# A change to a kernel

A Trainium2 kernel in raw Bass. Each change is traced through the code before it is run; then its result is given, and at the end why.

## The inputs

From the reference program:

~~~python
D_MODEL = 1024
BATCH = 1
SEQ = 256
DEPTH = 2
N_A_LAYERS = (DEPTH + 1) // 2
N_B_LAYERS = DEPTH // 2
N_DENSE = (DEPTH + 1) // 2
N_MOE = DEPTH // 2
MLA_HEADS = 8
QK_NOPE = 128
QK_ROPE = 64
V_HEAD = 128
Q_LORA = 384
KV_LORA = 256
ROPE_THETA = 10000.0
Q_BLOCK = 128
SWA_HEADS = 16
SWA_KV_HEADS = 2
SWA_HEAD_DIM = 64
WINDOW = 128
BLOCK = 128
REL_BUCKETS = 32
REL_MAX_DIST = 128
D_FF = 2816
N_EXPERTS = 8
TOP_K = 2
D_FF_EXPERT = 3584
EPS = 1e-6
NEG_INF = -1e30
kernel_name = "yoco_mla_swa_sink_t5_moe_trunk"
_drawn_inputs = setup_inputs
def setup_inputs(seed: int = 0) -> dict:
    key = jax.random.key(seed)
    ks = iter(jax.random.split(key, 40))
    f32 = jnp.float32
    def w(shape, fan_in):
        return jax.random.normal(next(ks), shape, f32) * (fan_in ** -0.5)
    def gain(shape):
        return 1.0 + 0.1 * jax.random.normal(next(ks), shape, f32)
    def small(shape, s=0.02):
        return s * jax.random.normal(next(ks), shape, f32)
    x = jax.random.normal(next(ks), (BATCH, SEQ, D_MODEL), f32)
    offset = jax.random.randint(next(ks), (BATCH, 1), 0, 1024, dtype=jnp.int32)
    positions = (offset + jnp.arange(SEQ, dtype=jnp.int32)[None, :]).astype(jnp.int32)
    kvw = SWA_KV_HEADS * SWA_HEAD_DIM
    return {
        "x": x,
        "positions": positions,
        "mla_w_in": w((N_A_LAYERS, D_MODEL, Q_LORA + KV_LORA + QK_ROPE), D_MODEL),
        "mla_g_q": gain((N_A_LAYERS, Q_LORA)),
        "mla_g_kv": gain((N_A_LAYERS, KV_LORA)),
        "mla_w_uq": w((N_A_LAYERS, Q_LORA, MLA_HEADS * (QK_NOPE + QK_ROPE)), Q_LORA),
        "mla_w_ukv": w((N_A_LAYERS, KV_LORA, MLA_HEADS * (QK_NOPE + V_HEAD)), KV_LORA),
        "mla_w_o": w((N_A_LAYERS, MLA_HEADS * V_HEAD, D_MODEL), MLA_HEADS * V_HEAD),
        "kv_g": gain((D_MODEL,)),
        "kv_w": w((D_MODEL, 2 * kvw), D_MODEL),
        "kv_b": small((2 * kvw,)),
        "swa_w_q": w((N_B_LAYERS, D_MODEL, SWA_HEADS * SWA_HEAD_DIM), D_MODEL),
        "swa_b_q": small((N_B_LAYERS, SWA_HEADS * SWA_HEAD_DIM)),
        "swa_sinks": small((N_B_LAYERS, SWA_HEADS), 0.5),
        "swa_w_o": w((N_B_LAYERS, SWA_HEADS * SWA_HEAD_DIM, D_MODEL), SWA_HEADS * SWA_HEAD_DIM),
        "swa_b_o": small((N_B_LAYERS, D_MODEL)),
        "rel_bias": small((REL_BUCKETS, SWA_HEADS), 0.5),
        "g_attn": gain((DEPTH, D_MODEL)),
        "g_ffn": gain((DEPTH, D_MODEL)),
        "ffn_w_gate": w((N_DENSE, D_MODEL, D_FF), D_MODEL),
        "ffn_w_up": w((N_DENSE, D_MODEL, D_FF), D_MODEL),
        "ffn_w_down": w((N_DENSE, D_FF, D_MODEL), D_FF),
        "moe_w_router": w((N_MOE, D_MODEL, N_EXPERTS), D_MODEL),
        "moe_w_gate": w((N_MOE, N_EXPERTS, D_MODEL, D_FF_EXPERT), D_MODEL),
        "moe_w_up": w((N_MOE, N_EXPERTS, D_MODEL, D_FF_EXPERT), D_MODEL),
        "moe_w_down": w((N_MOE, N_EXPERTS, D_FF_EXPERT, D_MODEL), D_FF_EXPERT),
        "g_final": gain((D_MODEL,)),
    }
def setup_inputs(seed=0):
    import zlib
    import numpy as np
    out = dict(_drawn_inputs(seed))
    spreads = {}
    factors = {'swa_b_q': 5.837, 'swa_sinks': 7.107}
    for name, (base, spread) in spreads.items():
        noise = np.random.default_rng([zlib.crc32(name.encode()), seed]).standard_normal(out[name].shape)
        drawn = base * np.exp(spread * noise) if base else spread * noise
        out[name] = __import__('jax').numpy.asarray(drawn.astype(out[name].dtype))
    for name, factor in factors.items():
        out[name] = (out[name] * factor).astype(out[name].dtype)
    return out
~~~

## The kernel

This version passes the check below. Parts that the changes do not touch are left out, as marked.

~~~python
from contextlib import ExitStack
import numpy as np
import concourse.bass as bass
from concourse import mybir
ALU = mybir.AluOpType
ACT = mybir.ActivationFunctionType
AX = mybir.AxisListType
F32 = mybir.dt.float32
F32R = mybir.dt.float32r
BF16 = mybir.dt.bfloat16
I32 = mybir.dt.int32
U32 = mybir.dt.uint32
P = 128
D = 1024
KD = D // P
S = 256
TT = S // P
# ... lines 18 to 31 left out
NE, DFE = 8, 3584
HALF_F = DFE // 2
CH = HALF_F // 4
TILES = HALF_F // P
GROUPS = ((0, 5), (5, 10), (10, TILES))
SLOTS = 96
NARROW = 64
REST = SLOTS - NARROW
SWEEPS = -(-S // SLOTS)
ITEMS_MAX = NE * SWEEPS
# ... lines 42 to 46 left out
FIRST_AT = 12
C_ID, C_TRI, C_ONE, C_MLA, C_WIN, C_IOTA = 0, 128, 256, 384, 768, 1024
C_E8 = C_IOTA + SLOTS
# ... lines 50 to 56 stand in the diff
MAGIC = 1.5 * 2.0 ** 23
TWO_PI = 2 * np.pi
C1 = float(np.float32(6.28125))
C2 = float(np.float32(np.round((TWO_PI - 6.28125) * 2 ** 20) / 2 ** 20))
C3 = float(np.float32(TWO_PI - 6.28125 - np.round((TWO_PI - 6.28125) * 2 ** 20) / 2 ** 20))
PI_LO = float(np.nextafter(np.float32(np.pi), np.float32(0)))
def constants():
    c = np.zeros((P, C_N), np.float32)
    r = np.arange(P)
    c[:, C_ID:C_ID + P] = np.eye(P)
    c[:, C_TRI:C_TRI + P] = r[:, None] < r[None, :]
    c[:, C_ONE:C_ONE + P] = 1.0
    causal = np.where(r[None, :] <= r[:, None], 0.0, NEG)
    c[:, C_MLA:C_MLA + P] = causal
    c[:, C_MLA + 2 * P:C_MLA + 3 * P] = causal
    c[:, C_WIN:C_WIN + P] = np.where(r[:, None] + P - r[None, :] < WINDOW, 0.0, NEG)
    c[:, C_WIN + P:C_WIN + 2 * P] = causal
    c[:, C_IOTA:C_IOTA + SLOTS] = np.arange(SLOTS)
    c[:, C_E8:C_E8 + NE] = np.arange(NE)
    exact = BUCKETS // 2
    log = [int(np.ceil(exact * 8.0 ** (j / 16) - 1e-9)) for j in range(1, BUCKETS - exact)]
    thr = [-1e9] + list(range(1, exact + 1)) + log
# ... lines 79 to 84 stand in the diff
        self.consts_loaded = sem("consts_loaded")
        self.x_loaded0 = sem("x_loaded0")
        self.x_loaded1 = sem("x_loaded1")
        self.smalls_loaded = sem("smalls_loaded")
        self.biasrows_loaded = sem("biasrows_loaded")
        self.rel_loaded = sem("rel_loaded")
# ... lines 91 to 103 left out
        self.ssq_ready = sem("ssq_ready")
        self.ms_ready = sem("ms_ready")
        self.rstd_ready = sem("rstd_ready")
        self.xn_ready = sem("xn_ready")
# ... lines 108 to 173 left out
        self.swo_mm = sem("swo_mm")
# ... lines 175 to 188 left out
        self.hh_ready = sem("hh_ready")
        self.tr_mm = sem("tr_mm")
        self.hhT_ready = sem("hhT_ready")
        self.down_mm = sem("down_mm")
# ... lines 193 to 198 stand in the diff
        self.xgT_ready_a = sem("xgT_ready_a")
        self.xgT_ready_v = sem("xgT_ready_v")
        self.selg_ready = sem("selg_ready")
# ... lines 202 to 204 left out
        self.h_added = sem("h_added")
def build(nc, x, positions, w_in, g_q, g_kv, w_uq, w_ukv, w_o, kv_g, kv_w, kv_b, swa_w_q, swa_b_q,
          swa_sinks, swa_w_o, swa_b_o, rel_bias, g_attn, g_ffn, f_gate, f_up, f_down, w_router,
          e_gate, e_up, e_down, g_final, consts, out):
    with ExitStack() as ctx:
        at = {}
        def sb(name, shape, dt=F32):
            t = ctx.enter_context(nc.sbuf_tensor(name, shape, dt))
            at[name] = nc.sbuf_base - 4 * int(np.prod(shape[1:]))
            return t
        def over(name, shape, under, columns):
            return nc.alloc_sbuf_tensor_at(name, shape, F32R, offset=at[under] + 4 * columns)
        ps = ctx.enter_context(nc.psum_tensor("ps", [P, 8, 512], F32))
        s = Semaphores(lambda name: ctx.enter_context(nc.semaphore(name)))
        slot_landed = [s.slot0, s.slot1, s.slot2, s.slot3, s.slot4, s.slot5, s.slot6]
        ring = sb("ring", [P, RING, SLOT])
        h = sb("h", [P, TT, D])
        xn = sb("xn", [P, TT, D])
        xT = sb("xT", [P, KD, S])
        xT2 = sb("xT2", [P, KD, S])
        arena = sb("arena", [P, 12288])
        cst = sb("cst", [P, C_N])
        vecs = sb("vecs", [V_N, P])
        vecT = sb("vecT", [P, V_N])
# ... lines 229 to 235 stand in the diff
        n_items = sb("n_items", [P, 2], I32)
        wide = sb("wide", [P, ITEMS_MAX], I32)
        order = sb("order", [P, NE], I32)
        place_of = sb("place_of", [P, 8, NE])
        place_of2 = sb("place_of2", [P, 8, NE])
        slots = sb("slots", [P, TT, ITEMS_MAX + 1])
        gates = sb("gates", [P, TT, ITEMS_MAX + 1])
        rt = sb("rt", [P, TT, 72])
        ridx = sb("ridx", [P, TT, 8], U32)
        ident = cst[:, C_ID:C_ID + P]
        def gcol(base, k):
            return vecT[:, base + k:base + k + 1]
        used = [0]
        def carve(n, pattern=None, **dims):
            v = arena[:, used[0]:used[0] + n]
            used[0] += n
            return v.rearrange(pattern, **dims) if pattern else v
        cq = carve(TT * QL, "p (t n) -> p t n", t=TT)
        ckv = carve(TT * KVL, "p (t n) -> p t n", t=TT)
        cqT = carve(3 * S, "p (k n) -> p k n", k=3)
        ckvT = carve(2 * S, "p (k n) -> p k n", k=2)
        qT = carve(MH * S, "p (k n) -> p k n", k=MH)
        qr = carve(TT * MH * ROPE, "p (t n) -> p t n", t=TT)
        qrT = carve(4 * S, "p (k n) -> p k n", k=4)
        krT = carve(S)
        kr = carve(TT * P, "p (t n) -> p t n", t=TT)
        probs = carve(MH * 3 * P, "p (k n) -> p k n", k=MH)
        pT = carve(2 * 3 * P, "p (k n) -> p k n", k=2)
        cosn = carve(TT * 2 * HALF, "p (t n) -> p t n", t=TT)
        ang = carve(6 * TT * HALF, "p (a t n) -> p a t n", a=6, t=TT)
        rtmp = carve(2 * MH * HALF, "p (a n) -> p a n", a=2)
        mstat = carve(MH * 8, "p (k n) -> p k n", k=MH)
        QK_BANK = (2, 3, 6, 7, 6, 7, 6, 7)
        kT = xn[:].rearrange("p t n -> p (t n)").rearrange("p (k n) -> p k n", k=MH)
        v_rows = xT[:].rearrange("p k n -> p (k n)").rearrange("p (t n) -> p t n", t=TT)
# ... lines 271 to 274 left out
        xT_hi = over("xT_hi", [P, KD, S], "xT", 0)
# ... lines 276 to 278 left out
        fhh = carve(2 * FC, "p (a n) -> p a n", a=2)
        fsg = carve(2 * FC, "p (a n) -> p a n", a=2)
        BIAS0 = used[0]
        bias0 = carve(AH * P, "p (k n) -> p k n", k=AH)
        bias1 = carve(AH * S, "p (k n) -> p k n", k=AH)
        onehot = sb("onehot", [P, 2, 3, P], BF16)
        assert used[0] <= 12288
        posq_i = sb("posq_i", [P, S], I32)
        posq = sb("posq", [P, S])
        posk_i = sb("posk_i", [P, 96], I32)
        posk = sb("posk", [P, 96])
        tabs_h = sb("tabs_h", [P, 2, 64])
        tabs = sb("tabs", [P, 64])
        tab_parts = sb("tab_parts", [P, 3, 64], BF16)
# ... lines 293 to 297 left out
        GATHER_BANK, DOWN_BANK = 4, 6
        Q_BANK = (0, 5, 5, 5)
        SCORE_BANK, SOUT_BANK = (2, 3, 4, 7), 6
        def head_at(n):
            return 4 * (n // 4) + (0, 2, 1, 3)[n % 4]
        sqT = carve(G * S, "p (k n) -> p k n", k=G)
# ... lines 304 to 310 stand in the diff
        soT = xT2
        bo_row = xn[:, 0, :]
        used[0] = 0
        sel = carve(TT * SLOTS, "p (t n) -> p t n", t=TT)
        selg = carve(TT * SLOTS, "p (t n) -> p t n", t=TT)
        sgt = carve(TT * P, "p (t n) -> p t n", t=TT)
        xgT = carve(KD * SLOTS, "p (k n) -> p k n", k=KD)
        hh = carve(HALF_F)
        sg = carve(2 * CH, "p (a n) -> p a n", a=2)
        hhT = carve(2 * TILES * SLOTS, "p (a j n) -> p a j n", a=2, j=TILES)
        ysb = carve(D)
        gfin = xT2[:].rearrange("p k n -> p (k n)")[:, 0:D]
# ... lines 323 to 450 left out
        def _(sp):
# ... lines 452 to 466 left out
            sp.dma_start(cst[:], consts).then_inc(s.consts_loaded, 16)
# ... lines 468 to 514 left out
            with sp.Fori(1, NE) as i:
                load_item(i, sp.value_load(order[0:1, bass.ds(i, 1)], min_val=0, max_val=NE - 1), False)
            items = sp.value_load(n_items[0:1, 0:1], min_val=NE, max_val=ITEMS_MAX)
            for sweep in range(1, SWEEPS):
                with sp.If(items > sweep * NE):
                    with sp.Fori(0, NE) as e:
                        load_item(e + sweep * NE, sp.value_load(order[0:1, bass.ds(e, 1)], min_val=0, max_val=NE - 1), False)
                with sp.Else():
                    sp.nop()
            sp.wait_ge(s.out_stored, 32)
        @block.gpsimd
        def _(pool):
# ... lines 527 to 533 stand in the diff
                more.append((posk_i[32 * kk:32 * kk + 32, 0:64], positions[0:1, 64 * kk:64 * kk + 64].to_broadcast([32, 64])))
                more.append((posk_i[32 * kk:32 * kk + 32, 64:96], positions[0:1, 32 * kk:32 * kk + 32].to_broadcast([32, 32])))
            done = [0]
            def rstd(dst, src, n=1):
                done[0] += 1
                pool.wait_ge(s.ms_ready, done[0])
                nc.gpsimd.tensor_tensor(stat[:, dst:dst + n], stat[:, src:src + n], cst[:, C_MH:C_MH + n], ALU.pow).then_inc(s.rstd_ready, 1)
# ... lines 541 to 551 left out
            for kk in range(4):
                c = slice(AH * kk, AH * kk + AH)
                pool.dma_start(tabs_h[32 * kk:32 * kk + 32, 0, c], rel_bias).then_inc(s.rel_loaded, 16)
                pool.dma_start(tabs_h[32 * kk + 1:32 * kk + 32, 1, c], rel_bias[0:31, :]).then_inc(s.rel_loaded, 16)
            rstd_rows()
# ... lines 557 to 567 stand in the diff
            pool.wait_ge(s.ahead_loaded, 32)
            pool.wait_ge(s.gu_read, 2)
            for n, m in enumerate(AHEAD):
# ... lines 571 to 573 left out
        def _(act):
            def squares(t):
                act.activation(xn[:, t, :], h[:, t, :], ACT.Square, accum_out=stat[:, t:t + 1]).then_inc(s.ssq_ready, 1)
            act.wait_ge(s.x_loaded0, 16)
            squares(0)
            act.wait_ge(s.x_loaded1, 16)
            squares(1)
            act.wait_ge(s.vecT_mm, 1)
            act.copy(vecT[:], ps[:, 0, 0:V_N]).then_inc(s.vecT_ready, 1)
# ... lines 583 to 585 left out
            for t in range(TT):
                act.wait_ge(s.latq_mm, t + 1)
                act.activation(cq[:, t, :], ps[:, 4 + t, 0:QL], ACT.Square, accum_out=stat[:, t:t + 1]).then_inc(s.ssq_ready, 1)
            for t in range(TT):
                act.wait_ge(s.latkv_mm, t + 1)
                act.activation(ckv[:, t, :], ps[:, 6 + t, 0:KVL], ACT.Square, accum_out=stat[:, 6 + t:7 + t]).then_inc(s.ssq_ready, 1)
            for u in range(8):
                if u == 2:
                    act.wait_ge(s.cT_mm, 2)
                    for k in range(2):
                        act.activation(ckvT[:, k, :], ps[:, 0, k * S:(k + 1) * S], ACT.Copy, scale=gcol(V_GKV, k)).then_inc(s.ckvT_ready, 1)
                    act.wait_ge(s.cT_mm, 3)
                    act.copy(krT, ps[:, 1, 0:S]).then_inc(s.krT_ready, 1)
                act.wait_ge(s.qk_mm, u + 1)
                dst = qT if u < 4 else kT
                act.copy(dst[:, 2 * (u % 4):2 * (u % 4) + 2, :], ps[:, QK_BANK[u], :].rearrange("p (k n) -> p k n", k=2)).then_inc(s.qk_ready, 1)
            for n in range(4):
                t, half = n // 2, n % 2
                act.wait_ge(s.ukv_v_mm, n + 1)
                act.copy(v_rows[:, t, half * 512:(half + 1) * 512], ps[:, n, :]).then_inc(s.v_ready, 1)
            for i in range(MH + 1):
                if i < MH:
                    act.wait_ge(s.negmax_ready, 2 * i + 2)
                    st = mstat[:, i, :]
                    act.activation(probs[:, i, 0:P], probs[:, i, 0:P], ACT.Exp, scale=MLA_SCALE, bias=st[:, 2:3],
                                   accum_out=st[:, 4:5]).then_inc(s.exp_ready, 1)
                    act.activation(probs[:, i, P:3 * P], probs[:, i, P:3 * P], ACT.Exp, scale=MLA_SCALE, bias=st[:, 3:4],
                                   accum_out=st[:, 5:6]).then_inc(s.exp_ready, 1)
                if i >= 1:
# ... lines 615 to 617 left out
                    act.copy(pT[:, (i - 1) % 2, :], ps[:, 4 + (i - 1) % 2, 0:3 * P]).then_inc(s.pT_ready, 1)
            def w_hi_part(q):
# ... lines 620 to 623 left out
                act.copy(hi, w).then_inc(s.whi_ready, 1)
            w_hi_part(0)
            w_hi_part(1)
            for t in range(TT):
                act.wait_ge(s.h_attn0, 2 * t + 2)
                squares(t)
                for b in range(2):
                    act.wait_ge(s.xg_ready, 2 * t + b + 1)
                    act.copy(xT_hi[:, 4 * b:4 * b + 4, t * P:(t + 1) * P], x_gained(t, b)).then_inc(s.xhi_ready, 1)
            for q in range(2, NU + 2):
# ... lines 634 to 643 left out
                for c, t in rows_T_of(q - 2):
# ... lines 645 to 647 left out
                    act.copy(hidden_T_place(fhhT_hi, c, t), hidden_T_bank(c, t)).then_inc(s.fhhT_hi_ready, 1)
# ... lines 649 to 652 left out
            act.activation(skT, ps[:, 4, 0:S], ACT.Identity, bias=gcol(V_KVB, 0)).then_inc(s.kT_ready, 1)
            for t in range(TT):
                act.wait_ge(s.sv_mm, t + 1)
                act.copy(sv[:, t, :], ps[:, 7 if t == 0 else 5, 0:P]).then_inc(s.sv_ready, 1)
            def sq_evac(u):
                act.wait_ge(s.sq_mm, u + 1)
                for j in range(2):
                    g = 2 * u + j
                    act.activation(sqT[:, g, :], ps[:, Q_BANK[u], j * S:(j + 1) * S], ACT.Identity, bias=gcol(V_BQ, g)).then_inc(s.sq_ready, 1)
            def sexp(i):
# ... lines 663 to 665 left out
                act.activation(bias0[:, i, :], bias0[:, i, :], ACT.Exp, bias=sstat[:, 1, 0, i:i + 1],
                               accum_out=sstat[:, 4, 0, i:i + 1]).then_inc(s.sexp_ready, 1)
                act.activation(bias1[:, i, :], bias1[:, i, :], ACT.Exp, bias=sstat[:, 1, 1, i:i + 1],
                               accum_out=sstat[:, 4, 1, i:i + 1]).then_inc(s.sexp_ready, 1)
            def spT_evac(n):
# ... lines 671 to 673 left out
                act.copy(spT[:, n % 4, :], ps[:, n % 2, 0:3 * P]).then_inc(s.spT_ready, 1)
            def swa_out(p):
                v = p % 2
                act.wait_ge(s.spv_mm, p + 1)
                act.copy(soT[:, 4 * v + p // 2, :], ps[:, SOUT_BANK, 0:S]).then_inc(s.soT_ready, 1)
# ... lines 679 to 705 left out
            spT_evac(14)
            spT_evac(15)
            swa_out(6)
# ... lines 709 to 715 stand in the diff
                c, a = n % 4, n % 2
                act.wait_ge(s.gu_mm, i * 8 + (n + 2))
                act.wait_ge(s.hh_ready, i * 8 + max(n - 1, 0) + 1)
# ... lines 719 to 723 left out
                act.activation(sg[64:SLOTS, a, :], ps[SLOTS:P, c, 0:CH], ACT.Silu).then_inc(s.sg_ready, 1)
            def hhT_evac(i, half, n, narrow):
                act.wait_ge(s.tr_mm, i * 6 + (3 * half + n + 2))
                m = NARROW if narrow else SLOTS
                j0, j1 = GROUPS[n]
                src = ps[:, T_BANK[half][n], 0:(j1 - j0) * SLOTS].rearrange("p (j n) -> p j n", j=j1 - j0)
                act.copy(hhT[:, half, j0:j1, 0:m], src[:, :, 0:m]).then_inc(s.hhT_ready, 1)
            act.sem_inc(s.sg_ready, 1)
# ... lines 732 to 741 stand in the diff
                act.wait_ge(s.sgt_mm, i + 2)
                act.copy(sgt[0:SLOTS].rearrange("p t n -> p (t n)"), ps[0:SLOTS, 7, 0:S]).then_inc(s.sgt_ready, 1)
                for half in range(2):
                    for c in range(4):
                        silu_part(i, 4 * half + c, narrow)
# ... lines 747 to 753 stand in the diff
                    return
                act.copy(ysb[NARROW:SLOTS, 512:1024], ps[SLOTS:P, DOWN_BANK, :]).then_inc(s.act_chain, 1)
                act.copy(ysb[0:SLOTS, 0:512], ps[0:SLOTS, DOWN_BANK, :]).then_inc(s.y_ready_a, 1)
            with act.Fori(0, items) as i:
                many = act.value_load(wide[0:1, bass.ds(i, 1)], min_val=0, max_val=1)
# ... lines 759 to 762 left out
            for t in range(TT):
                act.wait_ge(s.h_added, items * 4 + (2 * t + 3))
                act.activation(xT[:].rearrange("p k n -> p (k n)")[:, t * D:(t + 1) * D], h[:, t, :], ACT.Square,
                               accum_out=stat[:, t:t + 1]).then_inc(s.ssq_ready, 1)
            orow = out[0].rearrange("(t p) d -> t p d", p=P)
            for t in range(TT):
                act.wait_ge(s.xn_ready, 9 + t)
                act.dma_start(orow[t], xn[:, t, :]).then_inc(s.out_stored, 16)
        @block.tensor
        def _(pe):
            def rows_to_T(n, t, off):
                pe.wait_ge(s.xn_ready, 2 * n + t + 1)
                for k in range(KD):
                    mm = pe.transpose(ps[:, off + 2 * t + k // 4, (k % 4) * P:(k % 4 + 1) * P], xn[:, t, k * P:(k + 1) * P], ident)
# ... lines 777 to 779 left out
            pe.transpose(ps[:, 0, 0:V_N], vecs[:], ident[0:V_N, 0:V_N]).then_inc(s.vecT_mm, 1)
# ... lines 781 to 783 left out
            for name, bank, n, sem in (("win_q", 4, QL, s.latq_mm), ("win_kv", 6, KVL + ROPE, s.latkv_mm)):
                weights_here(pe, name)
                w = w_of(name)
                for t in range(TT):
                    pe.wait_ge(s.xT_ready, 2 * t + 2)
                    for k in range(KD):
                        mm = pe.matmul(ps[:, bank + t, 0:n], xT[:, k, t * P:(t + 1) * P], w[:, k, :],
# ... lines 791 to 952 left out
            def ffn_T(c, t):
# ... lines 954 to 957 left out
                bank = hidden_T_bank(c, t)
# ... lines 959 to 995 left out
            for t in range(TT):
# ... lines 997 to 1005 left out
                pe.matmul(ps[:, b, 0:P], cst[0:1, C_ONE:C_ONE + P], kvb_row[0:1, :], start=False, stop=True).then_inc(s.sv_mm, 1)
# ... lines 1007 to 1035 left out
            def sprobs_T(n):
# ... lines 1037 to 1042 left out
                pe.transpose(ps[:, n % 2, 2 * P:3 * P], bias1[:, i, P:2 * P], ident).then_inc(s.spT_mm, 1)
# ... lines 1044 to 1057 left out
            def swo_product(n, tiles, first, last):
# ... lines 1059 to 1063 left out
                if last:
                    mm.then_inc(s.swo_mm, 1)
# ... lines 1066 to 1107 left out
            swo_product(1, (2, 6), False, False)
            spv(7)
            swo_product(2, (2, 6), False, False)
# ... lines 1111 to 1116 stand in the diff
                    k = 4 * half + j
                    mm = pe.transpose(ps[:, HT_BANK[2 * t + half], j * P:(j + 1) * P], h[:, t, k * P:(k + 1) * P], ident)
                mm.then_inc(s.hT_mm, 1)
# ... lines 1120 to 1126 stand in the diff
            h_to_T(0, 0)
            h_to_T(0, 1)
            swo_product(3, range(4), True, False)
            h_to_T(1, 0)
            swo_product(3, range(4, KD), False, True)
# ... lines 1132 to 1139 stand in the diff
            pe.matmul(ps[:, 1, 0:8], tri, m0, start=True, stop=True)
            pe.matmul(ps[:, 1, 8:16], ones, m0, start=True, stop=False)
            pe.matmul(ps[:, 1, 8:16], tri, m1, start=False, stop=True).then_inc(s.route_cum_mm, 1)
            pe.matmul(ps[:, 3, 0:8], ones, m0, start=True, stop=False)
            pe.matmul(ps[:, 3, 0:8], ones, m1, start=False, stop=True).then_inc(s.route_cum_mm, 1)
            def gather():
                for k in range(KD):
                    for t in range(TT):
                        mm = pe.matmul(ps[:, GATHER_BANK + k // 4, (k % 4) * SLOTS:(k % 4 + 1) * SLOTS], xn[:, t, k * P:(k + 1) * P], sel[:, t, :],
# ... lines 1149 to 1152 left out
            def wide_step(bank, slots, left, right, first, last):
                thirds = [slots[:, 32 * j:32 * j + 32] for j in range(3)]
                for j in range(3):
                    pe.matmul(ps[32 * j:32 * j + 32, bank, :], thirds[j], left, start=first, stop=last)
                pe.matmul(ps[SLOTS:P, bank, :], thirds[2], right, start=first, stop=last)
                for j, cols in ((0, 0), (1, 0), (0, LASTQ), (1, LASTQ)):
                    q = 32 * j + cols // 4
                    mm = pe.matmul(ps[q:q + 32, bank + 1, 0:LASTQ], thirds[j], right[:, cols:cols + LASTQ], start=first, stop=last)
                return mm
            def wide_products(i, half, k, lhs, wg, wu):
# ... lines 1163 to 1169 left out
                def ups_of(c):
                    for j in range(3):
                        pe.matmul(ps[32 * j:32 * j + 32, c, 0:CH], thirds[j], wu[:, c * CH:(c + 1) * CH], start=first, stop=last)
                    mm = pe.matmul(ps[SLOTS:P, c, 0:CH], thirds[2], wg[:, c * CH:(c + 1) * CH], start=first, stop=last)
# ... lines 1174 to 1176 left out
                for c in (0, 2):
                    if first and half == 1:
                        pe.wait_ge(s.hh_ready, i * 8 + (c + 3))
# ... lines 1180 to 1183 left out
            def narrow_products(i, half, k, lhs, wg, wu):
                for c in range(4):
                    if k == 0 and half == 1:
                        pe.wait_ge(s.hh_ready, i * 8 + (c + 2))
# ... lines 1188 to 1193 left out
            def products(i, half, k, narrow):
# ... lines 1195 to 1197 left out
                if half == 0 and k == 0:
                    pe.wait_ge(s.xgT_ready_v, i + 2)
                if half == 0 and k == (4 if narrow else 0):
                    pe.wait_ge(s.xgT_ready_a, i + 2)
# ... lines 1202 to 1207 left out
            def scatter(i, t):
                if t == 0:
                    pe.wait_ge(s.y_ready_a, i + 1)
                    pe.wait_ge(s.y_ready_v, i + 1)
                    pe.wait_ge(s.sgt_ready, i + 1)
                for half in range(2):
                    j = 2 * t + half
                    if t == 1:
                        pe.wait_ge(s.h_added, i * 4 + (half + 2))
                    pe.matmul(ps[:, SCATTER_BANK[j], :], sgt[0:SLOTS, t, :], ysb[0:SLOTS, half * 512:(half + 1) * 512],
                              start=True, stop=True).then_inc(s.scat_mm, 1)
            def scatter_T(i):
                pe.wait_ge(s.selg_ready, i * 2 + 3)
                pe.wait_ge(s.h_added, i * 4 + 5)
                pe.transpose(ps[0:SLOTS, 7, 0:P], selg[:, 0, :], ident)
                pe.transpose(ps[0:SLOTS, 7, P:2 * P], selg[:, 1, :], ident).then_inc(s.sgt_mm, 1)
            def hidden_T(i, half, n, narrow):
                if n == 0:
                    pe.wait_ge(s.hh_ready, i * 8 + (4 * half + 5))
# ... lines 1227 to 1231 left out
                for j in range(j0, j1):
                    m = NARROW if narrow and j > j0 else SLOTS
                    c0 = (j - j0) * SLOTS
                    mm = pe.transpose(ps[:, T_BANK[half][n], c0:c0 + m], hh[0:m, :].rearrange("m (p j) -> m j p", j=TILES)[:, j, :], ident[0:m, 0:m])
                mm.then_inc(s.tr_mm, 1)
            def down(i, half, j, narrow):
# ... lines 1238 to 1247 left out
                if narrow:
                    lhs = hhT[:, half, j, 0:NARROW]
                    pe.matmul(ps[0:NARROW, DOWN_BANK, :], lhs, w[:, 0:512], start=first, stop=last)
                    mm = pe.matmul(ps[64:64 + NARROW, DOWN_BANK + 1, :], lhs, w[:, 512:1024], start=first, stop=last)
                else:
                    mm = wide_step(DOWN_BANK, hhT[:, half, j, :], w[:, 0:512], w[:, 512:1024], first, last)
                mm.then_inc(s.down_mm, 1)
# ... lines 1255 to 1260 stand in the diff
            def pe_item(i, narrow):
                for k in range(KD):
                    products(i, 0, k, narrow)
# ... lines 1264 to 1277 left out
                pe.wait_ge(s.sel_ready, i * 2 + 5)
# ... lines 1279 to 1281 left out
            with nc.Fori(0, items, engines=[mybir.EngineType.PE], hint_back_edge=True) as i:
                many = pe.value_load(wide[0:1, bass.ds(i, 1)], min_val=0, max_val=1)
# ... lines 1284 to 1290 left out
        def _(dve):
            chain = [0]
            def link(ins):
                chain[0] += 1
                ins.then_inc(s.dve_chain, 1)
                dve.wait_ge(s.dve_chain, chain[0])
            squares, norms = [0], [0]
            def mean_squares(dst, src, width, n=1, tiles=1):
                squares[0] += tiles
                norms[0] += 1
                dve.wait_ge(s.ssq_ready, squares[0])
                dve.tensor_scalar(stat[:, dst:dst + n], stat[:, src:src + n], 1.0 / width, EPS, ALU.mult, ALU.add).then_inc(s.ms_ready, 1)
            def norm_rows(t, gain=None):
                mean_squares(2 + t, t, D)
                dve.wait_ge(s.rstd_ready, norms[0])
                if gain is None:
                    dve.tensor_scalar(xn[:, t, :], h[:, t, :], stat[:, 4 + t:5 + t], None, ALU.mult).then_inc(s.xn_ready, 1)
                else:
                    dve.scalar_tensor_tensor(out=xn[:, t, :], in0=h[:, t, :], scalar=stat[:, 4 + t:5 + t], in1=gain,
                                             op0=ALU.mult, op1=ALU.mult).then_inc(s.xn_ready, 1)
# ... lines 1311 to 1343 left out
            for t in range(TT):
                dve.tensor_scalar(cq[:, t, :], ps[:, 4 + t, 0:QL], stat[:, 12 + t:13 + t], None, ALU.mult).then_inc(s.cq_ready, 1)
            mean_squares(10, 6, KVL, 2, 2)
            dve.wait_ge(s.cT_mm, 1)
            for k in range(3):
                dve.tensor_scalar(cqT[:, k, :], ps[:, k // 2, (k % 2) * S:(k % 2 + 1) * S], gcol(V_GQ, k), None, ALU.mult).then_inc(s.cqT_ready, 1)
            dve.wait_ge(s.rstd_ready, 4)
            for t in range(TT):
                dve.tensor_scalar(ckv[:, t, :], ps[:, 6 + t, 0:KVL], stat[:, 14 + t:15 + t], None, ALU.mult).then_inc(s.ckv_ready, 1)
# ... lines 1353 to 1365 left out
            for t in range(TT):
# ... lines 1367 to 1371 left out
                sin = cosn[:, t:t + 1, HALF:2 * HALF].to_broadcast([P, MH, HALF])
# ... lines 1373 to 1380 left out
                dve.tensor_tensor(o[:, :, HALF:ROPE], a, b, ALU.add).then_inc(s.qrope_ready, 1)
# ... lines 1382 to 1385 left out
            def mla_max(i):
                dve.wait_ge(s.score_mm, i + 1)
                st = mstat[:, i, :]
                dve.tensor_tensor(probs[:, i, :], ps[:, i % 4, 0:3 * P], cst[:, C_MLA:C_MLA + 3 * P], ALU.add).then_inc(s.s_ready, 1)
# ... lines 1390 to 1402 left out
            for i in range(MH + 3):
                if i < MH:
                    mla_max(i)
                if 1 <= i <= MH:
                    mla_norm(i - 1)
# ... lines 1408 to 1414 stand in the diff
            dve.wait_ge(s.rel_loaded, 16 * 8)
            by_h = [tabs_h[:, n, :].rearrange("p (k v g) -> p k v g", k=4, v=KVH) for n in range(2)]
            dve.tensor_tensor(tabs[:].rearrange("p (k g v) -> p k v g", k=4, v=KVH), by_h[0], by_h[1], ALU.subtract).then_inc(s.table_step, 1)
# ... lines 1418 to 1424 left out
            def add_out(n, mm, done, bank=(0, 1, 2, 3)):
# ... lines 1426 to 1428 left out
                dve.tensor_tensor(hv, hv, ps[:, bank[n], :], ALU.add).then_inc(done, 1)
# ... lines 1430 to 1436 left out
            def evac_xT_split(t):
                dve.wait_ge(s.xT_mm, 2 + t + 1)
                for b in range(2):
                    src = ps[:, 4 + 2 * t + b, :].rearrange("p (k n) -> p k n", k=4)
                    g = vecT[:, V_GF0 + 4 * b:V_GF0 + 4 * b + 4].unsqueeze(2).to_broadcast([P, 4, P])
# ... lines 1442 to 1463 left out
            def bias_out(r):
                dve.wait_ge(s.bias_mm, r + 1)
                for dst, c0, nj, m, n in ((bias1, 0, 2, C_WIN, S), (bias0, 128, 1, C_WIN + P, P)):
# ... lines 1467 to 1469 left out
                    dve.tensor_tensor(o, src, mask.unsqueeze(3).to_broadcast([P, nj, 4, AH]), ALU.add).then_inc(s.bias_ready, 1)
# ... lines 1471 to 1484 left out
            def ffn_add(n):
# ... lines 1486 to 1491 left out
                dve.tensor_tensor(hv, hv, ps[:, 5 + n % 2, :], ALU.add).then_inc(s.fh_added, 1)
# ... lines 1493 to 1517 left out
            evac_xT(2, 0, 0, xT, V_GA1)
            norm_rows(1)
            evac_xT(2, 1, 0, xT2, V_KVG)
            evac_xT(2, 1, 0, xT, V_GA1)
            def swa_scores(q):
                for i in range(4 * q, 4 * q + 4):
                    dve.wait_ge(s.sscore_mm, i + 1)
                    b = SCORE_BANK[i % 4]
                    dve.scalar_tensor_tensor(out=bias0[:, i, :], in0=ps[:, b, 0:P], scalar=SWA_SCALE, in1=bias0[:, i, :],
                                             op0=ALU.mult, op1=ALU.add).then_inc(s.ss_ready, 1)
                    dve.scalar_tensor_tensor(out=bias1[:, i, :], in0=ps[:, b, P:3 * P], scalar=SWA_SCALE, in1=bias1[:, i, :],
                                             op0=ALU.mult, op1=ALU.add).then_inc(s.ss_ready, 1)
# ... lines 1530 to 1533 left out
                sk = sinks[:, c].unsqueeze(1).to_broadcast([P, 2, 4])
# ... lines 1535 to 1537 left out
            def swa_norm(q):
# ... lines 1539 to 1541 left out
                link(dve.tensor_tensor(sstat[:, 6, :, c], sstat[:, 4, :, c], sstat[:, 3, :, c], ALU.add))
# ... lines 1543 to 1550 left out
            swa_norm(1)
            swa_scores(2)
            swa_scores(3)
# ... lines 1554 to 1586 stand in the diff
            link(dve.max_index(ridx[:, 1, :], top[:, 1, :], lg[:, 1, :]))
            link(dve.tensor_copy(idx, ridx[:]))
            dve.tensor_tensor(o1, e8, idx[:, :, 0:1].to_broadcast([P, TT, NE]), ALU.is_equal)
            link(dve.tensor_tensor(o2, e8, idx[:, :, 1:2].to_broadcast([P, TT, NE]), ALU.is_equal))
# ... lines 1591 to 1605 stand in the diff
            key, last_e, apart, moved = place_of[:, 0, :], place_of[:, 1, 0:2], place_of[:, 2, :], place_of[:, 4:8, :]
            link(dve.scalar_tensor_tensor(out=key, in0=counts, scalar=NARROW + 0.5, in1=e_row, op0=ALU.is_lt, op1=ALU.mult))
            link(dve.tensor_reduce(last_e[:, 0:1], key, AX.X, ALU.max))
            link(dve.tensor_scalar(last_e[:, 1:2], last_e[:, 0:1], 0.0, NE - 1.0, ALU.is_equal, ALU.mult))
            link(dve.tensor_tensor(last_e[:, 0:1], last_e[:, 0:1], last_e[:, 1:2], ALU.add))
            dve.tensor_scalar(key, e_row, NE - 1.5, None, ALU.is_ge)
            link(dve.tensor_scalar(apart, e_row, last_e[:, 0:1], None, ALU.is_equal))
            link(dve.tensor_tensor(apart, apart, key, ALU.subtract))
            def in_order(v, n):
                both = apart.unsqueeze(1).to_broadcast([P, n, NE])
                part, total = place_of2[:, 0:n, :], place_of2[:, 4:4 + n, 0:1]
                link(dve.tensor_tensor(part, v, both, ALU.mult))
                link(dve.tensor_reduce(total, part, AX.X, ALU.add))
                link(dve.tensor_tensor(part, both, total.to_broadcast([P, n, NE]), ALU.mult))
                link(dve.tensor_tensor(v, v, part, ALU.subtract))
            dve.tensor_copy(moved[:, 0:2, :], cum)
# ... lines 1622 to 1624 left out
            cum, counts = moved[:, 0:2, :], moved[:, 2, :]
            link(dve.tensor_copy(order[:], moved[:, 3, :]))
            for w in range(SWEEPS):
                link(dve.tensor_scalar(slots[:, :, w * NE:(w + 1) * NE], cum, -1.0 - w * SLOTS, None, ALU.add))
            top_count, more = rt[:, 0, 24:25], rt[:, 0, 25:25 + SWEEPS - 1]
            link(dve.tensor_reduce(top_count, counts, AX.X, ALU.max))
            for w in range(1, SWEEPS):
                link(dve.tensor_scalar(more[:, w - 1:w], top_count, w * SLOTS + 0.5, float(NE), ALU.is_ge, ALU.mult))
            link(dve.tensor_reduce(rt[:, 0, 28:29], more, AX.X, ALU.add))
            link(dve.tensor_scalar(n_items[:, 0:1], rt[:, 0, 28:29], float(NE), None, ALU.add))
            for w in range(SWEEPS):
                wide_w = dve.tensor_scalar(wide[:, w * NE:(w + 1) * NE], counts, w * SLOTS + NARROW + 0.5, None, ALU.is_ge)
# ... lines 1637 to 1641 left out
            link(dve.tensor_scalar(z[:, :, 2:3], z[:, :, 1:2], 1.0, None, ALU.add))
            link(dve.reciprocal(z[:, :, 3:4], z[:, :, 2:3]))
            link(dve.tensor_tensor(z[:, :, 4:5], z[:, :, 1:2], z[:, :, 3:4], ALU.mult))
            link(dve.tensor_tensor(g1, o1, z[:, :, 3:4].to_broadcast([P, TT, NE]), ALU.mult))
            link(dve.tensor_tensor(o2, o2, z[:, :, 4:5].to_broadcast([P, TT, NE]), ALU.mult))
            link(dve.tensor_tensor(g1, g1, o2, ALU.add))
            in_order(g1, TT)
            for w in range(SWEEPS):
                link(dve.tensor_copy(gates[:, :, w * NE:(w + 1) * NE], g1))
            iota = cst[:, C_IOTA:C_IOTA + SLOTS]
            items = dve.value_load(n_items[0:1, 0:1], min_val=NE, max_val=ITEMS_MAX)
            def add_rows(i, j):
# ... lines 1654 to 1656 left out
                dve.tensor_tensor(hv, hv, ps[:, SCATTER_BANK[j], :], ALU.add).then_inc(s.h_added, 1)
            def dve_item(i, narrow):
                for j in range(4):
                    add_rows(i, j)
                dve.wait_ge(s.sgt_mm, i + 1)
                for t in range(TT):
# ... lines 1663 to 1669 stand in the diff
                    dve.wait_ge(s.sg_ready, i * 16 + (2 * n + 3))
# ... lines 1671 to 1677 stand in the diff
                else:
                    dve.tensor_copy(ysb[0:NARROW, 512:768], ps[0:NARROW, DOWN_BANK + 1, 0:LASTQ]).then_inc(s.y_last, 1)
                    dve.tensor_copy(ysb[0:NARROW, 768:1024], ps[64:64 + NARROW, DOWN_BANK + 1, 0:LASTQ]).then_inc(s.y_ready_v, 1)
            with dve.Fori(0, items) as i:
                many = dve.value_load(wide[0:1, bass.ds(i, 1)], min_val=0, max_val=1)
                with dve.If(many > 0):
                    dve_item(i, False)
                with dve.Else():
# ... lines 1686 to 1692 stand in the diff
        "swa_w_q", "swa_b_q", "swa_sinks", "swa_w_o", "swa_b_o", "rel_bias", "g_attn", "g_ffn", "ffn_w_gate", "ffn_w_up",
        "ffn_w_down", "moe_w_router", "moe_w_gate", "moe_w_up", "moe_w_down", "g_final"]
def kernel(**inputs):
# ... lines 1696 to 1699 left out
    for name in _INS:
        a = np.ascontiguousarray(inputs[name])
# ... lines 1702 to 1704 left out
    args.append(nc.dram_tensor("consts", (P, C_N), F32, kind="ExternalInput").ap())
    args.append(nc.dram_tensor("out_0", (1, S, D), F32, kind="ExternalOutput").ap())
# ... lines 1707 to 1709 left out
~~~

## The check

Each version is built for the chip and then run in the instruction-level simulator with its race detector on. The run must end, and the outputs must be finite and agree with the reference within bounds. A version can fail by a data race, a semaphore race, a deadlock, NaN or inf, wrong values, a read of memory that it has not written, or a refusal by the build. The simulator fills memory that was never written with NaN and refuses most reads of bytes that still belong to an earlier tile. The race detector takes semaphore waits and drains, with what follows from them, as order. Queue order serves between TensorE's matmuls and transposes, except in the row-tile case below; on another engine it does not order a compute instruction's write after an earlier compute instruction's read, whatever the distance. It also counts as data races, when nothing orders them, two engines on one PSUM bank and 32-partition quadrant, reads included; two matmuls from different row tiles of one tiling mode into one bank and quadrant; and two Pool instructions in which different Q7 cores both read or both write the same 16 partitions, the cores being counted from each operand's start partition. A wait on an engine's compute instruction covers its earlier compute instructions. Most reads of SBUF or PSUM bytes last written under another tensor's name are refused, padding included.

## Change 1, to the kernel above

~~~diff
--- before.py
+++ after.py
@@ -50,7 +50,8 @@
 C_THR = C_E8 + NE
 C_INV = C_THR + 1
 C_MH = C_INV + HALF
-C_N = C_MH + TT
+C_NEXT = C_MH + TT
+C_N = C_NEXT + SLOTS
 V_GA0, V_GF0, V_GA1, V_KVG, V_GQ, V_GKV, V_KVB, V_BQ = 0, 8, 16, 24, 32, 35, 37, 38
 V_GF1 = V_BQ + G
 V_N = V_GF1 + KD
@@ -79,6 +80,7 @@
     c[:, C_THR] = np.tile(np.array(thr, np.float32), P // BUCKETS)
     c[:, C_INV:C_INV + HALF] = (10000.0 ** (-np.arange(HALF) / HALF)).astype(np.float32)
     c[:, C_MH:C_MH + TT] = -0.5
+    c[:, C_NEXT:C_NEXT + SLOTS] = np.arange(SLOTS) + 1
     return c
 class Semaphores:
     def __init__(self, sem):
@@ -193,6 +195,7 @@
         self.y_ready_a = sem("y_ready_a")
         self.y_ready_v = sem("y_ready_v")
         self.y_last = sem("y_last")
+        self.cleared = sem("cleared")
         self.sel_ready = sem("sel_ready")
         self.gath_mm = sem("gath_mm")
         self.gath_first = sem("gath_first")
@@ -229,7 +232,7 @@
         pos_i = sb("pos_i", [P, TT], I32)
         pos_f = sb("pos_f", [P, TT])
         stat = sb("stat", [P, 16])
-        wr = sb("wr", [P, KD, NE])
+        wr = sb("wr", [P, 2 * KD - 1, NE])
         kvb_row = sb("kvb_row", [1, P])
         sinks_h = sb("sinks_h", [P, AH])
         sinks = sb("sinks", [P, AH])
@@ -304,7 +307,6 @@
         skT = carve(S)
         sv = carve(TT * P, "p (t n) -> p t n", t=TT)
         spT = carve(4 * 3 * P, "p (k n) -> p k n", k=4)
-        grow = carve(D)
         assert used[0] <= BIAS0
         used[0] = BIAS0 + AH * 3 * P
         sstat = carve(8 * 2 * AH, "p (a b n) -> p a b n", a=8, b=2)
@@ -527,7 +529,7 @@
             more = [
                 (posq_i[:], positions[0:1, :].to_broadcast([P, S])),
                 (kvb_row[:], kv_b[P:2 * P].rearrange("(a n) -> a n", a=1)),
-                (wr[:], w_router[0].rearrange("(k p) e -> p k e", p=P)),
+                (wr[:, 0:KD, :], w_router[0].rearrange("(k p) e -> p k e", p=P)),
                 (sinks_h[:], swa_sinks[0:1, :].to_broadcast([P, AH])),
             ]
             for kk in range(4):
@@ -557,11 +559,15 @@
             rstd_rows()
             pool.wait_ge(s.sv_mm, 2)
             pool.dma_start(bo_row, swa_b_o[0:1, :].to_broadcast([P, D])).then_inc(s.rel_loaded, 16)
-            pool.dma_start(grow, g_ffn[1:2, :].to_broadcast([P, D])).then_inc(s.rel_loaded, 16)
-            pool.wait_ge(s.rel_loaded, 16 * 10)
+            pool.wait_ge(s.rel_loaded, 16 * 9)
             pool.wait_ge(s.xn_ready, 6)
             for t in range(TT):
                 nc.gpsimd.tensor_tensor(h[:, t, :], h[:, t, :], bo_row, ALU.add).then_inc(s.bo_added, 1)
+            pool.wait_ge(s.swo_mm, 2)
+            for v in (slots[:, :, ITEMS_MAX:ITEMS_MAX + 1], ):
+                nc.gpsimd.memset(v, -1.0).then_inc(s.cleared, 1)
+            for v in (gates[:, :, ITEMS_MAX:ITEMS_MAX + 1], ysb[:], sgt[:], hh[:]):
+                nc.gpsimd.memset(v, 0.0).then_inc(s.cleared, 1)
             rstd_rows()
             pool.wait_ge(s.swo_mm, 4)
             pool.dma_start(gfin, g_final.rearrange("(a n) -> a n", a=1).to_broadcast([P, D])).then_inc(s.rel_loaded, 16)
@@ -709,7 +715,9 @@
             swa_out(7)
             for t in range(TT):
                 act.wait_ge(s.h_attn1, 2 * t + 2)
-                squares(t)
+                act.activation(hhT[:].rearrange("p a j n -> p (a j n)")[:, 0:D], h[:, t, :], ACT.Square,
+                               accum_out=stat[:, t:t + 1]).then_inc(s.ssq_ready, 1)
+                act.copy(xn[:, t, :], h[:, t, :]).then_inc(s.xn_ready, 1)
             act.wait_ge(s.gate_arg, 1)
             act.activation(rt[:, :, 49:50], rt[:, :, 48:49], ACT.Exp).then_inc(s.gate_exp, 1)
             def silu_part(i, n, narrow):
@@ -732,10 +740,16 @@
             act.sem_inc(s.hhT_ready, 1)
             act.sem_inc(s.y_ready_a, 1)
             act.sem_inc(s.sgt_ready, 1)
+            def upper_xgT(n):
+                for j in range(4):
+                    ins = act.activation(xgT[:, 4 + j, :], ps[:, GATHER_BANK + 1, j * SLOTS:(j + 1) * SLOTS], ACT.Copy, scale=gcol(V_GF1, 4 + j))
+                ins.then_inc(s.xgT_ready_a, n)
             act.wait_ge(s.gath_first, 2)
-            act.copy(xgT[:, 0:4, :].rearrange("p k n -> p (k n)"), ps[:, GATHER_BANK, 0:4 * SLOTS]).then_inc(s.xgT_ready_v, 1)
+            for j in range(4):
+                ins = act.activation(xgT[:, j, :], ps[:, GATHER_BANK, j * SLOTS:(j + 1) * SLOTS], ACT.Copy, scale=gcol(V_GF1, j))
+            ins.then_inc(s.xgT_ready_v, 1)
             act.wait_ge(s.gath_mm, 2)
-            act.copy(xgT[:, 4:8, :].rearrange("p k n -> p (k n)"), ps[:, GATHER_BANK + 1, 0:4 * SLOTS]).then_inc(s.xgT_ready_a, 2)
+            upper_xgT(2)
             act.wait_ge(s.counts_ready, 1)
             items = act.value_load(n_items[0:1, 0:1], min_val=NE, max_val=ITEMS_MAX)
             def act_item(i, narrow):
@@ -747,7 +761,7 @@
                     for n in range(3):
                         hhT_evac(i, half, n, narrow)
                 act.wait_ge(s.gath_mm, i + 3)
-                act.copy(xgT[:, 4:8, :].rearrange("p k n -> p (k n)"), ps[:, GATHER_BANK + 1, 0:4 * SLOTS]).then_inc(s.xgT_ready_a, 1)
+                upper_xgT(1)
                 act.wait_ge(s.down_mm, i * (2 * TILES) + (2 * TILES + 1))
                 if narrow:
                     act.copy(ysb[0:NARROW, 0:512], ps[0:NARROW, DOWN_BANK, :]).then_inc(s.y_ready_a, 1)
@@ -1111,6 +1125,8 @@
             pe.wait_ge(s.soT_ready, 8)
             swo_product(0, (3, 7), False, True)
             swo_product(1, (3, 7), False, True)
+            def keep_busy(bank, n):
+                pe.matmul(ps[:, bank, 0:n], ident, cst[:, 0:n], start=True, stop=True)
             def h_to_T(t, half):
                 pe.wait_ge(s.h_attn1, 2 * t + half + 1)
                 for j in range(4):
@@ -1120,7 +1136,8 @@
             def router(t, half):
                 pe.wait_ge(s.hT_ready, 2 * t + half + 1)
                 for k in range(4 * half, 4 * half + 4):
-                    mm = pe.matmul(ps[:, 2, t * NE:(t + 1) * NE], xT[:, k, t * P:(t + 1) * P], wr[:, k, :], start=(k == 0), stop=(k == KD - 1))
+                    mm = pe.matmul(ps[:, 2, t * KD * NE:(t + 1) * KD * NE], xT[:, k, t * P:(t + 1) * P],
+                                   wr[:, k:k + KD, :].rearrange("p k n -> p (k n)"), start=(k == 0), stop=(k == KD - 1))
                 if half == 1:
                     mm.then_inc(s.router_mm, 1)
             swo_product(2, (3, 7), False, True)
@@ -1132,8 +1149,11 @@
             router(0, 0)
             router(0, 1)
             router(1, 0)
+            keep_busy(5, 256)
             h_to_T(1, 1)
             router(1, 1)
+            keep_busy(7, 512)
+            keep_busy(7, 384)
             pe.wait_ge(s.route_mask, 1)
             tri, ones = cst[:, C_TRI:C_TRI + P], cst[:, C_ONE:C_ONE + P]
             m0, m1 = rt[:, 0, 8:16], rt[:, 1, 8:16]
@@ -1255,6 +1275,7 @@
             for q in (s.gu_mm, s.gu_read, s.tr_mm, s.down_mm, s.gath_mm, s.gath_first, s.sgt_mm, s.scat_mm):
                 pe.sem_inc(q, 1)
             pe.wait_ge(s.sel_ready, 3)
+            pe.wait_ge(s.xn_ready, 8)
             gather()
             pe.wait_ge(s.counts_ready, 1)
             items = pe.value_load(n_items[0:1, 0:1], min_val=NE, max_val=ITEMS_MAX)
@@ -1408,7 +1429,7 @@
                 if i >= 3:
                     mla_out(i - 3)
             dve.wait_ge(s.biasrows_loaded, 16 * 12)
-            link(dve.tensor_tensor(wr[:], wr[:], vecT[:, V_GF1:V_GF1 + KD].unsqueeze(2).to_broadcast([P, KD, NE]), ALU.mult))
+            link(dve.tensor_tensor(wr[:, 0:KD, :], wr[:, 0:KD, :], vecT[:, V_GF1:V_GF1 + KD].unsqueeze(2).to_broadcast([P, KD, NE]), ALU.mult))
             link(dve.tensor_copy(posq[:], posq_i[:]))
             link(dve.tensor_copy(posk[:], posk_i[:]))
             link(dve.tensor_scalar(posk[:], posk[:], cst[:, C_THR:C_THR + 1], None, ALU.add))
@@ -1554,33 +1575,28 @@
             swa_norm(2)
             swa_norm(3)
             dve.wait_ge(s.bo_added, 2)
-            dve.wait_ge(s.rel_loaded, 16 * 10)
             def evac_hT(t, half):
                 dve.wait_ge(s.hT_mm, 2 * t + half + 1)
                 src = ps[:, HT_BANK[2 * t + half], :].rearrange("p (k n) -> p k n", k=4)
                 dve.tensor_copy(xT[:, 4 * half:4 * half + 4, t * P:(t + 1) * P], src).then_inc(s.hT_ready, 1)
             add_out(0, s.swo_mm, s.h_attn1, SWO_BANK)
             add_out(1, s.swo_mm, s.h_attn1, SWO_BANK)
-            norm_rows(0, grow)
             add_out(2, s.swo_mm, s.h_attn1, SWO_BANK)
             evac_hT(0, 0)
             evac_hT(0, 1)
+            mean_squares(2, 0, D)
             evac_hT(1, 0)
-            dve.memset(ysb[:], 0.0).then_inc(s.y_last, 1)
-            dve.memset(sgt[:], 0.0).then_inc(s.y_last, 1)
-            dve.memset(hh[:], 0.0).then_inc(s.y_last, 1)
-            dve.memset(slots[:, :, ITEMS_MAX:ITEMS_MAX + 1], -1.0).then_inc(s.y_last, 1)
-            dve.memset(gates[:, :, ITEMS_MAX:ITEMS_MAX + 1], 0.0).then_inc(s.y_last, 1)
-            for q in (s.sel_ready, s.selg_ready, s.hh_ready, s.y_ready_v, s.xgT_ready_v, s.h_added):
-                dve.sem_inc(q, 1)
             add_out(3, s.swo_mm, s.h_attn1, SWO_BANK)
             evac_hT(1, 1)
             mean_squares(3, 1, D)
+            dve.wait_ge(s.cleared, 5)
+            for q in (s.sel_ready, s.selg_ready, s.hh_ready, s.y_ready_v, s.xgT_ready_v, s.h_added):
+                dve.sem_inc(q, 1)
             lg, mask, top, idx = (rt[:, :, 8 * n:8 * n + 8] for n in range(4))
             o1, o2, z, g1 = (rt[:, :, 8 * n:8 * n + 8] for n in range(4, 8))
             e8 = cst[:, C_E8:C_E8 + NE].unsqueeze(1).to_broadcast([P, TT, NE])
             dve.wait_ge(s.router_mm, 2)
-            link(dve.tensor_copy(lg, ps[:, 2, 0:TT * NE].rearrange("p (t n) -> p t n", t=TT)))
+            link(dve.tensor_copy(lg, ps[:, 2, 0:TT * KD * NE].rearrange("p (t k n) -> p t k n", t=TT, k=KD)[:, :, 0, :]))
             dve.max(top[:, 0, :], lg[:, 0, :])
             link(dve.max(top[:, 1, :], lg[:, 1, :]))
             dve.max_index(ridx[:, 0, :], top[:, 0, :], lg[:, 0, :])
@@ -1591,15 +1607,13 @@
             dve.tensor_tensor(mask, o1, o2, ALU.add).then_inc(s.route_mask, 1)
             link(dve.tensor_tensor(z[:, :, 0:1], top[:, :, 1:2], top[:, :, 0:1], ALU.subtract))
             dve.wait_ge(s.rstd_ready, norms[0])
-            dve.scalar_tensor_tensor(out=xn[:, 1, :], in0=h[:, 1, :], scalar=stat[:, 5:6], in1=grow,
-                                     op0=ALU.mult, op1=ALU.mult).then_inc(s.xn_ready, 1)
             dve.tensor_tensor(z[:, :, 0:1], z[:, :, 0:1], stat[:, 4:6].unsqueeze(2), ALU.mult).then_inc(s.gate_arg, 1)
             dve.wait_ge(s.route_cum_mm, 1)
             cum = rt[:, :, 64:72]
             link(dve.scalar_tensor_tensor(out=cum, in0=ps[:, 1, 0:TT * NE].rearrange("p (t n) -> p t n", t=TT), scalar=1.0, in1=mask,
                                           op0=ALU.add, op1=ALU.mult))
             for t in range(TT):
-                dve.tensor_scalar(sel[:, t, :], cst[:, C_IOTA:C_IOTA + SLOTS], 1.0, cum[:, t, 0:1], ALU.add, ALU.is_equal).then_inc(s.sel_ready, 1)
+                dve.tensor_scalar(sel[:, t, :], cst[:, C_NEXT:C_NEXT + SLOTS], cum[:, t, 0:1], stat[:, 4 + t:5 + t], ALU.is_equal, ALU.mult).then_inc(s.sel_ready, 1)
             dve.wait_ge(s.route_cum_mm, 2)
             e_row = cst[:, C_E8:C_E8 + NE]
             counts = ps[:, 3, 0:8]
@@ -1663,7 +1677,7 @@
                     dve.tensor_scalar(selg[:, t, :], iota, slots[:, t, bass.ds(i, 1)], gates[:, t, bass.ds(i, 1)], ALU.is_equal, ALU.mult).then_inc(s.selg_ready, 1)
                 dve.wait_ge(s.gath_mm, i + 2)
                 for t in range(TT):
-                    dve.tensor_scalar(sel[:, t, :], iota, slots[:, t, bass.ds(i + 1, 1)], None, ALU.is_equal).then_inc(s.sel_ready, 1)
+                    dve.tensor_scalar(sel[:, t, :], iota, slots[:, t, bass.ds(i + 1, 1)], stat[:, 4 + t:5 + t], ALU.is_equal, ALU.mult).then_inc(s.sel_ready, 1)
                 for n in range(8):
                     half, c, a = n // 4, n % 4, n % 2
                     m = NARROW if narrow else SLOTS
@@ -1671,7 +1685,8 @@
                     dve.wait_ge(s.tr_mm, i * 6 + (3 * half + 1))
                     dve.tensor_tensor(hh[0:m, c * CH:(c + 1) * CH], sg[0:m, a, :], ps[0:m, c, 0:CH], ALU.mult).then_inc(s.hh_ready, 1)
                 dve.wait_ge(s.gath_first, i + 3)
-                dve.tensor_copy(xgT[:, 0:4, :].rearrange("p k n -> p (k n)"), ps[:, GATHER_BANK, 0:4 * SLOTS]).then_inc(s.xgT_ready_v, 1)
+                dve.tensor_tensor(xgT[:, 0:4, :], ps[:, GATHER_BANK, 0:4 * SLOTS].rearrange("p (k n) -> p k n", k=4),
+                                  vecT[:, V_GF1:V_GF1 + 4].unsqueeze(2).to_broadcast([P, 4, SLOTS]), ALU.mult).then_inc(s.xgT_ready_v, 1)
                 dve.wait_ge(s.down_mm, i * (2 * TILES) + (2 * TILES + 1))
                 if narrow:
                     dve.tensor_copy(ysb[0:NARROW, 512:1024], ps[64:64 + NARROW, DOWN_BANK + 1, :]).then_inc(s.y_ready_v, 1)
@@ -1686,7 +1701,7 @@
                     dve_item(i, True)
             for j in range(4):
                 add_rows(items, j)
-            dve.wait_ge(s.rel_loaded, 16 * 11)
+            dve.wait_ge(s.rel_loaded, 16 * 10)
             for t in range(TT):
                 norm_rows(t, gfin)
 _INS = ["x", "positions", "mla_w_in", "mla_g_q", "mla_g_kv", "mla_w_uq", "mla_w_ukv", "mla_w_o", "kv_g", "kv_w", "kv_b",
~~~

### Trace

1. The hunks in order.
- `C_NEXT`: 96 new columns of `cst`, filled with 1..96.
- New semaphore `cleared`.
- `wr` grows from [P, 8, 8] to [P, 15, 8].
- `grow` carve removed.
- The router DMA now targets `wr[:, 0:KD, :]`.
- Pool: `grow` DMA dropped, `rel_loaded` wait 160 to 144; after `swo_mm >= 2`, five memsets (`slots`, `gates`, `ysb`, `sgt`, `hh`) increment `cleared`.
- ACT: Square output goes to `hhT`; a new copy `h` to `xn` increments `xn_ready`.
- ACT: `xgT` evacuations become four scaled activations each (banks 4, 5).
- PE: `keep_busy` defined; router output widened to 64 columns per tile in bank 2, moving operand `wr[:, k:k + KD, :]`; `keep_busy` into banks 5 and 7.
- PE: `xn_ready >= 8` before the first `gather()`.
- DVE: gain multiply limited to `wr[:, 0:KD, :]`.
- DVE: `rel_loaded` wait, `norm_rows(0, grow)` and memsets removed; `mean_squares(2, 0, D)` added; `cleared >= 5` before the `sem_inc` loop; `lg` read strided.
- DVE: `xn[:, 1, :]` write removed; `sel` scaled by `stat[:, 4 + t]`, here and in `dve_item`; `xgT[:, 0:4]` scaled; last `rel_loaded` wait 176 to 160.

2. `rel_loaded`. Eight table DMAs give 128, `bo_row` 144, `gfin` 160. The waits `16 * 9` and `16 * 10` match. The `gfin` DMA is issued after Pool's own wait for 144, so 144 can only be met by the first nine.

3. `xn_ready`, `ssq_ready`, `ms_ready`. Two DVE increments of `xn_ready` (7 and 8) are replaced by two ACT increments, so `act.wait_ge(s.xn_ready, 9 + t)` still names the final `norm_rows`. `norm_rows(0, grow)` called `mean_squares(2 + t, t, D)` with t = 0, which is the call now written out; `squares` and `norms` keep their counts. The counts hold.

4. The new write of `xn`. `bo_row` is `xn[:, 0, :]`, read by Pool's adds. ACT waits `h_attn1 >= 2`, which DVE raises after `dve.wait_ge(s.bo_added, 2)`. That chain puts the Pool reads before the copy. PE reads `xn` in `gather()` behind the new wait for 8.

5. The Square output. Both trips write `hhT` flattened, columns 0:1024 of 2 × 14 × 96 = 2688. Arena offsets: `sel` 0, `selg` 192, `sgt` 384, `xgT` 640, `hh` 1408, `sg` 3200, `hhT` 4096 to 6784, `ysb` 6784 to 7808. Trip 1 rewrites the same bytes as trip 0 on ACT. Between them stands only `act.wait_ge(s.h_attn1, 4)`. Does increment 4 follow Square 0? DVE now runs `mean_squares(2, 0, D)`, which waits `ssq_ready` for Square 0, before `add_out(3, ...)`. So the second write is ordered after the first through DVE.

6. The Pool memsets over the arena. The older occupants are attention views. `swo_mm >= 2` comes from `swo_product(1, (3, 7), False, True)`, after `pe.wait_ge(s.soT_ready, 8)`, which follows ACT's last `swa_out` and the last `spv`. DVE's `swa_norm(3)` precedes the transposes that feed that `spv`; the linking waits are left out. The five memsets touch disjoint bytes from partition 0, so each core keeps its 16 partitions. Later users sit behind `dve.wait_ge(s.cleared, 5)` and the `sem_inc` loop; five increments meet 5. No fault is visible here.

7. Who writes `wr`? The tile is `sb("wr", [P, 2 * KD - 1, NE])`, rows 0 to 14, 120 columns per partition. The DMA writes `wr[:, 0:KD, :]`, rows 0 to 7. The DVE multiply reads and writes the same rows 0 to 7. No printed line, and no hunk, writes rows 8 to 14; the memset lists name `slots`, `gates`, `ysb`, `sgt`, `hh` only. Those rows did not exist before the change.

8. Who reads `wr`? `wr[:, k:k + KD, :].rearrange("p k n -> p (k n)")`:
- k = 0: rows 0 to 7, columns 0:64, all written.
- k = 1: rows 1 to 8, columns 8:72; columns 64:72 are unwritten.
- k = 4: rows 4 to 11; four rows unwritten.
- k = 7: rows 7 to 14; seven rows unwritten.
The slices stay inside the tile, so nothing is out of bounds. The second matmul of `router(0, 0)` is the first read of bytes that were never written, on every schedule.

9. Where do those bytes go? Output block j (columns 8j to 8j + 7 of `ps[:, 2, t*64:(t+1)*64]`) sums `xT[k]` against row k + j. Block 0 uses rows 0 to 7 and gives the true logits. Block 1 meets row 8 at k = 7, block 7 meets row 8 at k = 1. Blocks 1 to 7 would therefore take the NaN fill if the read itself is not flagged. `lg` copies `[:, :, 0, :]`, columns 0:8 and 64:72, so that NaN would stay in bank 2 and not enter `rt`. A later user of bank 2, `ups_of(c)` with c = 2, opens with `start=first`, which overwrites the elements it writes. The outputs can be finite; the read in step 8 remains.

10. Accumulation in bank 2. Order: t = 0 runs k = 0..7 and ends, then t = 1 starts with `start=True`. The Trainium skill, "PSUM — Partial Sum Buffer", states that a first matmul clears the written-bits of the bank and leaves data in place; tile 0's finished sums survive. 128 columns fit one bank.

11. `keep_busy`. Operands `ident` and `cst[:, 0:n]` are loaded, fp32, n at most 512. In the lines printed, bank 5 last appears as `Q_BANK`, bank 7 as a `SCORE_BANK`; both of these uses were evacuated upstream of `soT_ready >= 8`. `SWO_BANK` and `HT_BANK` are defined in lines left out, so a collision with `add_out(3, ...)` or `evac_hT` cannot be decided. If one exists it falls after `router(0, 0)` in PE order.

12. `sel` and the gains. `is_equal` with `cum`, then a multiply by `stat[:, 4 + t]`: two fp32 pointer scalars, legal. `C_NEXT` holds iota + 1 as before. `stat[:, 4:6]` is read after `rstd_ready >= norms[0]` and is next rewritten in the final `norm_rows`. Gathered values are h × rstd, then × `V_GF1` per partition, equal to the old product. ACT reads bank 4 behind `gath_first` and bank 5 behind `gath_mm`, as the replaced copies did; the increment on the fourth activation covers the first three.

13. `y_last` loses five increments. Its only printed use is an increment in `dve_item`; any wait on it would be in lines left out.

14. Weighing. Counts, arithmetic and the new orderings close. One fault is certain on every schedule: the router matmul at k = 1 reads `wr` row 8, which nothing has written. It comes ahead of the possible bank conflicts of step 11. The NaN would be confined to unread columns, so the version could slip through if the read itself is not flagged, and a NaN report is the second candidate. The forecast is a failure by a read of unwritten memory.

Verdict before the run: it reads memory that it has not written, or goes out of bounds (chance of passing: 24 in 100).

### Result

The version read memory that it had not written, or went out of bounds.

~~~text
RuntimeError: Attempt to read data for sbuf tensor wr (id: 18) accessed memory that's partially uninitialized
~~~

## Trying a fix

Steps 7 and 8 found this fault: the message's `wr` is the tile of 15 rows, of which only rows 0 to 7 are written. "Partially uninitialized" fits the k = 1 slice, whose columns 8:64 hold data and whose columns 64:72 do not. The repair writes rows 8 to 14 before `router(0, 0)`.

~~~diff
--- before.py
+++ after.py
@@ -1430,4 +1430,5 @@
                     mla_out(i - 3)
             dve.wait_ge(s.biasrows_loaded, 16 * 12)
+            dve.memset(wr[:, KD:2 * KD - 1, :], 0.0)
             link(dve.tensor_tensor(wr[:, 0:KD, :], wr[:, 0:KD, :], vecT[:, V_GF1:V_GF1 + KD].unsqueeze(2).to_broadcast([P, KD, NE]), ALU.mult))
             link(dve.tensor_copy(posq[:], posq_i[:]))
~~~

The memset fills columns 64:120, disjoint from the router DMA and the gain multiply. The next `link` wait covers it, and `hT_ready` carries it to PE before every router matmul. No semaphore count or tile size changes, and blocks 1 to 7 become finite while block 0 stays the same. The remaining risk is a fault hidden behind the first: a bank conflict of `keep_busy` with the left-out `SWO_BANK`, or the Pool memsets over the arena. A pass is likelier than not. Chance of passing: 80 in 100.

The patched version passed the check.

The run confirms that rows 8 to 14 of `wr` were the fault: nothing else was altered, and the check passes, though the patched version was not run on a chip. The memset cures the read by defining the bytes, without an added semaphore or wait. The logits come from block 0 as before. It gives up no part of the change, at the cost of one more Vector instruction. The feared bank and arena conflicts did not show, but no run tested `keep_busy` or the Pool memsets alone.

## Why change 1 failed

The rule that decides the case is the check's: a matmul's read of unwritten memory is refused, whether or not its products are used. Before the change, `wr` had 8 rows, the DMA loaded them all, and the router matmul took one row per k.

On a chip (not run) the stale rows would reach only columns 8 to 63 of each 64-column block in bank 2. The Trainium skill, "TensorE: Matmul & The Clock Gate", gives the product as `lhsT.T @ rhs`, so output columns do not mix, and `lg` takes only `[:, :, 0, :]`. By the printed code, only the checker objects.

The trace in hindsight. Steps 7 and 8 decided it, and both hold. The result settles step 14's doubt: the read is refused although its products would stay in unread columns. Step 6 (waits ahead of the memsets), step 11 (`SWO_BANK`, `HT_BANK`) and step 13 (waits on `y_last`) rested on left-out lines. The patched version keeps the Pool memsets and `keep_busy` unchanged and passes, so the simulator finds no conflict there. It also passes without the five lost `y_last` increments, so no wait in the left-out lines needed them. The trace named no second fault.

To carry over. When a tile is enlarged so that a sliding slice such as `k:k + KD` stays in bounds, list the rows that each trip reads and find a writer for every one, including rows whose products are discarded.
